# A change to a kernel

A Trainium2 kernel in raw Bass. Each change is traced through the code before it is run; then its result is given, and at the end why.

## The inputs

From the reference program:

~~~python
D_MODEL = 2048
BATCH = 1
SEQ = 256
DEPTH = 1
MIX_WIDTH = D_MODEL
GROUP_DIM = 128
CONV_WIDTH = MIX_WIDTH // 2
GM_WIDTH = MIX_WIDTH - CONV_WIDTH
CONV_GROUPS = CONV_WIDTH // GROUP_DIM
GM_HEADS = GM_WIDTH // GROUP_DIM
CONV_K = 3
CHUNK = 128
D_FF = 256 * math.ceil(8 * D_MODEL / 3 / 256)
N_MEM = 256
XA_HEADS = 4
XA_HEAD_DIM = D_MODEL // XA_HEADS
IN_COLS = 3 * CONV_WIDTH + 2 * GM_WIDTH
EPS = 1e-6
kernel_name = "hybrid_conv_gmlp_macaron_xattn"
_drawn_inputs = setup_inputs
def setup_inputs(seed: int = 0) -> dict:
    key = jax.random.key(seed)
    ks = jax.random.split(key, 32)
    f32 = jnp.float32
    def w(k, shape, fan_in):
        return jax.random.normal(k, shape, f32) * (fan_in ** -0.5)
    def gain(k, shape):
        return 1.0 + 0.1 * jax.random.normal(k, shape, f32)
    L = DEPTH
    return {
        "x": jax.random.normal(ks[0], (BATCH, SEQ, D_MODEL), f32),
        "mem": jax.random.normal(ks[1], (BATCH, N_MEM, D_MODEL), f32),
        "g_ffn1": gain(ks[2], (L, D_MODEL)),
        "w_ffn1_in": w(ks[3], (L, D_MODEL, 2 * D_FF), D_MODEL),
        "w_ffn1_out": w(ks[4], (L, D_FF, D_MODEL), D_FF),
        "g_mix": gain(ks[5], (L, D_MODEL)),
        "w_mix_in": w(ks[6], (L, D_MODEL, IN_COLS), D_MODEL),
        "conv_w": w(ks[7], (L, CONV_K, CONV_WIDTH), CONV_K),
        "conv_b": 0.01 * jax.random.normal(ks[8], (L, CONV_WIDTH), f32),
        "g_gm_v": gain(ks[9], (L, GM_WIDTH)),
        "w_spatial": w(ks[10], (L, GM_HEADS, CHUNK, CHUNK), CHUNK),
        "b_spatial": 1.0 + 0.1 * jax.random.normal(ks[11], (L, GM_HEADS, CHUNK), f32),
        "w_mix_out": w(ks[12], (L, MIX_WIDTH, D_MODEL), MIX_WIDTH),
        "g_xattn": gain(ks[13], (L, D_MODEL)),
        "g_mem": gain(ks[14], (L, D_MODEL)),
        "w_xq": w(ks[15], (L, D_MODEL, D_MODEL), D_MODEL),
        "w_xk": w(ks[16], (L, D_MODEL, D_MODEL), D_MODEL),
        "w_xv": w(ks[17], (L, D_MODEL, D_MODEL), D_MODEL),
        "w_xo": w(ks[18], (L, D_MODEL, D_MODEL), D_MODEL),
        "g_ffn2": gain(ks[19], (L, D_MODEL)),
        "w_ffn2_in": w(ks[20], (L, D_MODEL, 2 * D_FF), D_MODEL),
        "w_ffn2_out": w(ks[21], (L, D_FF, D_MODEL), D_FF),
        "g_final": gain(ks[22], (D_MODEL,)),
    }
def setup_inputs(seed=0):
    import zlib
    import numpy as np
    out = dict(_drawn_inputs(seed))
    spreads = {}
    factors = {'conv_b': 8.0, 'g_xattn': 8.0, 'g_mem': 5.592, 'g_ffn2': 7.575}
    for name, (base, spread) in spreads.items():
        noise = np.random.default_rng([zlib.crc32(name.encode()), seed]).standard_normal(out[name].shape)
        drawn = base * np.exp(spread * noise) if base else spread * noise
        out[name] = __import__('jax').numpy.asarray(drawn.astype(out[name].dtype))
    for name, factor in factors.items():
        out[name] = (out[name] * factor).astype(out[name].dtype)
    return out
~~~

## The kernel

This version passes the check below. Parts that the changes do not touch are left out, as marked.

~~~python
from contextlib import ExitStack
import concourse.bass as bass
from concourse import mybir
ALU = mybir.AluOpType
ACT = mybir.ActivationFunctionType
AX_X = mybir.AxisListType.X
F32 = mybir.dt.float32
F32R = mybir.dt.float32r
P = 128
TOK = 2
SEQ = TOK * P
Q = 32
BLK = 512
GW = 2 * BLK
SETW = 4 * BLK
RAW = 4
RING = 4
LATE = 13
EPS = 1e-6
XA_HEADS = 4
X_PARTS = ((0, 2), (2, 4), (4, 8), (8, 12), (12, 16))
def starts(steps):
    at, n = {}, 0
    for name, k in steps:
        at[name] = n
        n += k
    return at
def build(nc, x, mem, g_ffn1, w_ffn1_in, w_ffn1_out, g_mix, w_mix_in, conv_w, conv_b, g_gm_v, w_spatial, b_spatial,
          w_mix_out, g_xattn, g_mem, w_xq, w_xk, w_xv, w_xo, g_ffn2, w_ffn2_in, w_ffn2_out, g_final, out):
    D = x.shape[2]
    KD = D // P
    FF = w_ffn1_out.shape[1]
    KF = FF // P
    FG = FF // BLK
    HEADS = w_spatial.shape[1]
    HALF = GW // P
    HD = D // XA_HEADS
    DT = HD // P
    SCALE = float(HD) ** -0.5
    assert KD % RING == 0 and KF % RING == 0 and FG % 2 == 1 and D == 2 * GW and HEADS == HALF
    groups = [(f"ffn1_in{g}", KD) for g in range(FG)] + [("ffn1_out0", KF), ("ffn1_out1", KF)]
    groups += [(n, KD) for n in ("C", "H", "B", "V", "U", "mix_out0", "mix_out1", "q0", "q1", "k0", "k1", "v0", "v1",
                                 "xo0", "xo1")]
    groups += [(f"ffn2_in{g}", KD) for g in range(FG)] + [("ffn2_out0", KF), ("ffn2_out1", KF)]
    UNIT0 = starts(groups)
    UNITS = dict(groups)
    SET = {name: i % 2 for i, (name, _) in enumerate(groups)}
    def done(group):
        return UNIT0[group] + UNITS[group]
    f1 = [(f"ffn1_in{g}", 2) for g in range(FG)]
    f2 = [(f"ffn2_in{g}", 2) for g in range(FG)]
    TURN = starts([("x0", 4), ("x1", 4)] + f1 + [("ffn1_out0", 4), ("ffn1_out1", 4), ("H", 4), ("B", 4),
                  ("U", 4), ("mix_out0", 4), ("mix_out1", 4), ("q0", 4), ("q1", 4),
                  ("k0", 4), ("p0", 2), ("k1", 4), ("p1", 2), ("xo0", 4), ("xo1", 4)] + f2)
    HI = starts([("x0", 4), ("x1", 4)] + f1 + [("ffn1_out0", 4), ("ffn1_out1", 4), ("U", 4), ("mix_out0", 4),
                ("mix_out1", 4), ("q0", 4), ("q1", 4), ("k0", 4), ("p0", 2), ("k1", 4),
                ("p1", 2), ("pv0", 4), ("pv1", 4), ("xo0", 4), ("xo1", 4)] + f2)
    TAKEN = starts([("x0", 4), ("x1", 4)] + f1 + [("ffn1_out0", 4), ("ffn1_out1", 4), ("U", 4),
                   ("mix_out0", 4), ("mix_out1", 4), ("q0", 4), ("q1", 4), ("k0", 4),
                   ("p0", 2), ("k1", 4), ("p1", 2), ("pv0", 4), ("pv1", 4), ("xo0", 4), ("xo1", 4)] + f2)
    STAGED = starts([(f"ffn1_in{g}", 2) for g in range(FG)] + [(n, 2) for n in (
        "ffn1_out0", "ffn1_out1", "H", "B", "U", "mix_out0", "mix_out1", "q0", "q1", "k0", "k1", "xo0", "xo1")]
        + [(f"ffn2_in{g}", 2) for g in range(FG)] + [("ffn2_out0", 2), ("ffn2_out1", 2 * TOK)])
    SQUARED = starts([(n, 2) for n in ("x0", "x1", "ffn1_out0", "ffn1_out1", "mix_out0", "mix_out1", "mem0", "mem1",
                                       "xo0", "xo1", "ffn2_out0")] + [("ffn2_out1", 2 * TOK)])
    NORM = starts([(n, 1) for n in ("x", "ffn1", "v", "mix", "mem", "xo", "final0", "final1")])
    BASE = (nc.sbuf_base + 31) // 32 * 32
    KB = 1024
    PITCH = 256
    place = {"at": BASE}
    def lane(at, to):
        return at + (to - at) % PITCH
    def put(name, shape, dt, at=None):
        size = 4
        for s in shape[1:]:
            size *= s
        if at is None:
            at = place["at"]
            place["at"] = at + (size + 31) // 32 * 32
        return nc.alloc_sbuf_tensor_at(name, shape, dt, offset=at)
    h = put("h", [P, TOK, D], F32)
    LANE = place["at"] % PITCH
    xT_hi = put("xT_hi", [P, KD, SEQ], F32R)
    xT_lo = put("xT_lo", [P, KD, SEQ], F32R)
    raw = put("raw", [P, RAW, GW], F32)
    w_hi = put("w_hi", [P, RING, GW], F32R)
    w_lo = put("w_lo", [P, RING, GW], F32R)
    stage = put("stage", [P, TOK, GW], F32)
    scratch = put("scratch", [P, GW], F32)
    ident = put("ident", [P, P], F32)
    rows = put("rows", [P, P], F32)
    cols = put("cols", [P, P], F32)
    ssq = put("ssq", [P, 2, TOK], F32)
    ssq_end = put("ssq_end", [P, TOK, 2], F32)
    ms_part = put("ms_part", [P, TOK], F32)
    rstd = put("rstd", [P, TOK], F32)
    rstd_mem = put("rstd_mem", [P, TOK], F32)
    rstd_v = put("rstd_v", [P, TOK * HEADS], F32)
    ssv = put("ssv", [P, TOK * HEADS], F32)
    small = put("small", [P, 4, TOK * HEADS], F32)
    smax = put("smax", [P, 4], F32)
    nbias = put("nbias", [P, 4], F32)
    rsum = put("rsum", [P, 4], F32)
    rinv = put("rinv", [P, 4], F32)
    extra = lane(place["at"], LANE)
    g_v = put("g_v", [P, GW], F32, at=extra)
    ws = put("ws", [P, HEADS, P], F32, at=extra + 4 * KB)
    pT_hi = put("pT_hi", [P, XA_HEADS * 2, SEQ], F32R, at=extra)
    g_fin = put("g_fin", [P, D], F32, at=extra)
    big = extra + 8 * KB
    hidT_hi = put("hidT_hi", [P, KF, SEQ], F32R, at=big)
    hidT_lo = put("hidT_lo", [P, KF, SEQ], F32R, at=big + KF * KB)
    yT_hi = put("yT_hi", [P, KD, SEQ], F32R, at=big)
    yT_lo = put("yT_lo", [P, KD, SEQ], F32R, at=big + 16 * KB)
# ... lines 115 to 120 left out
    v_buf = put("v_buf", [P, TOK, GW], F32, at=big + 56 * KB)
    wsT = put("wsT", [P, HEADS, P], F32, at=big + 64 * KB)
    sg = put("sg", [P, TOK, GW], F32, at=big + 80 * KB)
    mem_nat = put("mem_nat", [P, TOK, D], F32, at=big + 64 * KB)
# ... lines 125 to 128 left out
    kT_hi, kT_lo = xT_hi, xT_lo
    assert big + 2 * KF * KB <= nc.sbuf_usable_end
    vectors = [("g_ffn1", g_ffn1[0], KD), ("g_mix", g_mix[0], KD), ("g_xattn", g_xattn[0], KD), ("g_mem", g_mem[0], KD),
               ("g_ffn2", g_ffn2[0], KD), ("conv_w", conv_w[0].rearrange("k c -> (k c)"), 3 * HALF),
               ("conv_b", conv_b[0], HALF), ("b_spatial", b_spatial[0].rearrange("h t -> (h t)"), HEADS)]
    ROW = starts([(n, k) for n, _, k in vectors])
    NROWS = sum(k for _, _, k in vectors)
    def col(name, k):
        return cols[:, ROW[name] + k:ROW[name] + k + 1]
    with ExitStack() as ctx:
        def sem(name):
            return ctx.enter_context(nc.semaphore(name))
        ps = ctx.enter_context(nc.psum_tensor("ps", [P, 2 * SETW], F32))
        def bank(s, c0, n):
            return ps[:, s * SETW + c0:s * SETW + c0 + n]
        raw_loaded = [sem(f"raw_loaded{i}") for i in range(RAW)]
        hi_ready = sem("hi_ready")
        lo_ready = sem("lo_ready")
        unit_used = sem("unit_used")
        staged = sem("staged")
        turned = sem("turned")
# ... lines 150 to 196 left out
        out_stored = sem("out_stored")
        block = ctx.enter_context(nc.Block())
        def ffn_in_src(w, col0):
            v = w[0].rearrange("(k p) (s n) -> k p s n", p=P, s=2)
            return lambda k: v[k][:, :, bass.ds(col0, BLK)]
        def cols_src(w, col0):
            v = w[0].rearrange("(k p) n -> k p n", p=P)
            return lambda k: v[k][:, col0:col0 + GW]
        @block.sync
        def _(sp):
            def load_units(src, unit0, n, k0=0):
                for k in range(k0, n):
                    dst = raw[:, k % RAW, :]
                    if len(src(k).shape) == 3:
                        dst = dst.rearrange("p (s n) -> p s n", s=2)
                    if not (isinstance(unit0, int) and unit0 + k < RAW):
                        sp.wait_ge(lo_ready, unit0 + (k - RAW + 1))
                    sp.dma_start(dst, src(k)).then_inc(raw_loaded[k % RAW], 16)
            def load_ffn_in(f, w, k0=0):
                u0 = UNIT0[f"ffn{f}_in0"]
                load_units(ffn_in_src(w, 0), u0, KD, k0)
                with sp.Fori(0, FG // 2) as i:
                    for j in range(2):
                        load_units(ffn_in_src(w, i * GW + (1 + j) * BLK), i * (2 * KD) + (u0 + (1 + j) * KD), KD)
            def load_pair(name, w, n):
                for c in range(2):
                    load_units(cols_src(w, c * GW), UNIT0[f"{name}{c}"], n)
            xv = x[0].rearrange("(t p) n -> p t n", p=P)
            first = ffn_in_src(w_ffn1_in, 0)
            def load_x(i):
                part = slice(X_PARTS[i][0] * P, X_PARTS[i][1] * P)
                sp.dma_start(h[:, :, part], xv[:, :, part]).then_inc(x_loaded[i], 16)
            load_x(0)
            load_units(first, 0, 1)
            load_x(1)
            load_units(first, 0, 2, 1)
            load_x(2)
            load_units(first, 0, 4, 2)
            load_x(3)
            load_x(4)
            load_ffn_in(1, w_ffn1_in, RAW)
            load_pair("ffn1_out", w_ffn1_out, KF)
            for name, c in (("C", 1), ("H", 2), ("B", 0), ("V", 4), ("U", 3)):
                load_units(cols_src(w_mix_in, c * GW), UNIT0[name], KD)
            sp.wait_ge(gated, 4)
            sp.dma_start(mem_nat[:, :, :], mem[0].rearrange("(t p) n -> p t n", p=P)).then_inc(mem_loaded, 16)
            load_pair("mix_out", w_mix_out, KD)
            load_pair("q", w_xq, KD)
            load_pair("k", w_xk, KD)
            load_pair("v", w_xv, KD)
            load_pair("xo", w_xo, KD)
            sp.wait_ge(pv_done, 8)
            sp.dma_start(g_fin[:, :], g_final.partition_broadcast(P)).then_inc(gfin_loaded, 16)
            load_ffn_in(2, w_ffn2_in)
            load_pair("ffn2_out", w_ffn2_out, KF)
            ov = out[0].rearrange("(t p) n -> p t n", p=P)
            for c in range(2):
                sp.wait_ge(out_ready[c], 1)
                sp.dma_start(ov[:, 0, c * GW:(c + 1) * GW], h[:, 0, c * GW:(c + 1) * GW]).then_inc(out_stored, 16)
            for c in (0, 1, 3, 2):
                sp.wait_ge(end_ready[c], 1)
                sp.dma_start(ov[:, 1, c * BLK:(c + 1) * BLK], h[:, 1, c * BLK:(c + 1) * BLK]).then_inc(out_stored, 16)
            sp.wait_ge(out_stored, 16 * 6)
        @block.gpsimd
        def _(pool):
            pool.memset(ident[:, :], 0.0).then_inc(ident_zero, 1)
            pool.wait_ge(ident_zero, 1)
            pool.affine_select(out=ident[:, :], in_=ident[:, :], compare_op=ALU.not_equal, fill=1.0, base=0,
                               pattern=[[-1, P]], channel_multiplier=1).then_inc(ident_ready, 1)
            pool.wait_ge(ws_loaded, 16)
            pool.affine_select(out=ws[:, :, :], in_=ws[:, :, :], compare_op=ALU.is_ge, fill=0.0, base=0,
                               pattern=[[0, HEADS], [-1, P]], channel_multiplier=1).then_inc(ws_masked, 1)
        @block.scalar
        def _(act):
            def hi_units(unit0, k0, k1):
                for k in range(k0, k1):
                    act.wait_ge(raw_loaded[k % RAW], unit0 * (16 // RAW) + 16 * (k // RAW + 1))
                    if not (isinstance(unit0, int) and unit0 + k < RING):
                        act.wait_ge(unit_used, unit0 + (k - RING + 1))
                    nc.scalar.activation(w_hi[:, k % RING, :], raw[:, k % RAW, :], ACT.Copy).then_inc(hi_ready, 1)
            def hi_scaled(dst, k0, g, s, name, b0=0, b1=4):
                for b in range(b0, b1):
                    act.wait_ge(turned, TURN[name] + b + 1)
                    for j in range(2):
                        k = 2 * b + j
                        ins = nc.scalar.activation(dst[:, k0 + k, :], bank(s, k * SEQ, SEQ), ACT.Copy, scale=col(g, k0 + k))
                    ins.then_inc(hi_taken, 1)
            def hi_mem(c, k0, k1):
                act.wait_ge(mem_turned, c + 1)
                for k in range(c * HALF + k0, c * HALF + k1):
                    nc.scalar.activation(memT_hi[:, k, :], memT_nat[:, k, :], ACT.Copy,
                                         scale=col("g_mem", k)).then_inc(mem_hi, 1)
            def hi_plain(dst, k0, s, banks, ready, first, b0=0):
                for b in range(banks):
                    act.wait_ge(ready, first + b + 1)
                    nc.scalar.activation(dst[:, bass.ds(k0 + 2 * b, 2), :].rearrange("p k t -> p (k t)"),
                                         bank(s, (b0 + b) * BLK, BLK), ACT.Copy).then_inc(hi_taken, 1)
            def squares(src, c, name):
                for t in range(TOK):
                    if SQUARED[name] + t > 0:
                        act.wait_ge(squared, SQUARED[name] + t)
                    nc.scalar.activation(scratch[:, :], src[:, t, c * GW:(c + 1) * GW], ACT.Square,
                                         accum_out=ssq[:, c, t:t + 1]).then_inc(squared, 1)
            def root(norm, n):
                act.wait_ge(ms_ready, NORM[norm] + 1)
                nc.scalar.activation(small[:, 1, 0:n], small[:, 0, 0:n], ACT.Sqrt).then_inc(root_ready, 1)
            def silu(s, used):
                act.wait_ge(unit_used, used)
                for t in range(TOK):
                    nc.scalar.activation(scratch[:, t * BLK:(t + 1) * BLK], bank(s, t * GW, BLK), ACT.Silu,
                                         scale=rstd[:, t:t + 1]).then_inc(silu_ready, 1)
            def resid(name, c, dst, g, first, half, at=8):
                hi_units(first, 0, 4)
                act.wait_ge(staged, STAGED[name] + TOK)
                squares(h, c, name)
                hi_units(first, 4, at)
                hi_scaled(dst, c * HALF, g, half, name)
            def resid_turned(name, c, dst, g, first, half):
                hi_units(first, 0, 4)
                act.wait_ge(staged, STAGED[name] + TOK)
                squares(h, c, name)
                hi_units(first, 4, 7)
                hi_scaled(dst, c * HALF, g, half, name, 0, 2)
                hi_units(first, 7, 12)
                hi_scaled(dst, c * HALF, g, half, name, 2, 4)
            def ffn_in(f, norm):
                u0 = UNIT0[f"ffn{f}_in0"]
                act.wait_ge(rstd_ready, NORM[norm] + 1)
                with act.Fori(0, FG // 2) as i:
                    for j in range(2):
                        unit0 = i * (2 * KD) + (u0 + (1 + j) * KD)
                        hi_units(unit0, 0, 4)
                        silu(j, unit0)
                        hi_units(unit0, 4, 11)
                        hi_plain(hidT_hi, i * 8 + 4 * j, j, 2, turned, i * 4 + (TURN[f"ffn{f}_in0"] + 2 * j))
                        hi_units(unit0, 11, KD)
            def ffn_out(f):
                last = f"ffn{f}_in{FG - 1}"
                u0 = UNIT0[f"ffn{f}_out0"]
                hi_units(u0, 0, 4)
                silu(SET[last], u0)
                hi_units(u0, 4, 11)
                hi_plain(hidT_hi, 4 * (FG - 1), SET[last], 2, turned, TURN[last])
                hi_units(u0, 11, KF)
            def load_rows(name, v, k, landed):
                act.dma_start(rows[ROW[name]:ROW[name] + k, :], v.rearrange("(r c) -> r c", c=P)).then_inc(landed, 16)
            load_rows(*vectors[0], gain_loaded)
            act.wait_ge(ident_ready, 1)
            nc.scalar.activation(small[:, 3, 0:1], ident[:, 0:1], ACT.Copy)
            act.wait_ge(cols_ready, 1)
            hi_scaled(xT_hi, 0, "g_ffn1", 1, "x0", 0, 1)
            act.wait_ge(raw_loaded[0], 16)
            nc.scalar.activation(w_hi[:, 0, 0:BLK], raw[:, 0, 0:BLK], ACT.Copy).then_inc(first_half, 1)
            nc.scalar.activation(w_hi[:, 0, BLK:GW], raw[:, 0, BLK:GW], ACT.Copy).then_inc(hi_ready, 1)
            hi_units(0, 1, 2)
            hi_scaled(xT_hi, 0, "g_ffn1", 1, "x0", 1, 2)
# ... lines 353 to 374 left out
            resid("ffn1_out0", 0, xT_hi, "g_mix", u, SET["ffn1_out0"], LATE)
            hi_units(u, LATE, KF)
            u = UNIT0["C"]
            resid_turned("ffn1_out1", 1, xT_hi, "g_mix", u, SET["ffn1_out1"])
# ... lines 379 to 382 left out
            hi_units(u, 0, 4)
            act.wait_ge(unit_used, done("C"))
            act.wait_ge(rstd_ready, NORM["ffn1"] + 1)
            for t in range(TOK):
                nc.scalar.activation(c_buf[:, t, :], bank(SET["C"], t * GW, GW), ACT.Copy,
                                     scale=rstd[:, t:t + 1]).then_inc(c_taken, 1)
            hi_units(u, 4, KD)
            u = UNIT0["B"]
            hi_units(u, 0, LATE)
            for b in range(4):
                act.wait_ge(turned, TURN["H"] + b + 1)
                nc.scalar.activation(zT[:, 2 * b:2 * b + 2, :].rearrange("p k t -> p (k t)"), bank(SET["H"], b * BLK, BLK),
                                     ACT.Copy)
                for k in (2 * b, 2 * b + 1):
                    nc.scalar.activation(convT[:, k, :], bank(SET["H"], k * SEQ, SEQ), ACT.Identity,
# ... lines 398 to 401 left out
            act.wait_ge(yc_product, 1)
            nc.scalar.activation(yT_hi[:, 0:HALF, :], convT[:, :, :], ACT.Copy).then_inc(yc_hi, 1)
            hi_units(u, LATE + 1, KD)
            u = UNIT0["U"]
            hi_units(u, 0, 4)
            act.wait_ge(unit_used, done("V"))
            for t in range(TOK):
                nc.scalar.activation(v_buf[:, t, :], bank(SET["V"], t * GW, GW), ACT.Copy,
# ... lines 410 to 469 left out
            for pair, running in enumerate(("v1", "xo0")):
                u = UNIT0[running]
                s = SET[f"v{pair}"]
                hi_units(u, 0, 4)
                act.wait_ge(unit_used, done(f"v{pair}"))
                act.wait_ge(rstd_ready, NORM["mem"] + 1)
                for t in range(TOK):
                    nc.scalar.activation(v_hi[:, t, :], bank(s, t * GW, GW), ACT.Copy,
                                         scale=rstd_mem[:, t:t + 1]).then_inc(v_rounded, 1)
                hi_units(u, 4, 9)
# ... lines 480 to 494 left out
            squares(h, 0, "ffn2_out0")
            hi_units(u, 4, KF)
            def end_square(n):
                act.wait_ge(staged, STAGED["ffn2_out1"] + n + 1)
                act.wait_ge(squared, SQUARED["ffn2_out1"] + n)
                nc.scalar.activation(scratch[:, 0:BLK], h[:, n // 2, GW + n % 2 * BLK:GW + (n % 2 + 1) * BLK], ACT.Square,
                                     accum_out=ssq_end[:, n // 2, n % 2:n % 2 + 1]).then_inc(squared, 1)
# ... lines 502 to 506 left out
            act.wait_ge(rstd_ready, NORM["final0"] + 1)
            nc.scalar.activation(h[:, 0, GW:D], stage[:, 0, :], ACT.Copy, scale=rstd[:, 0:1]).then_inc(out_ready[1], 1)
            end_square(3)
            root("final1", 1)
            act.wait_ge(rstd_ready, NORM["final1"] + 1)
            nc.scalar.activation(h[:, 1, BLK:GW], h[:, 1, BLK:GW], ACT.Copy, scale=rstd[:, 1:2]).then_inc(end_ready[1], 1)
            act.wait_ge(gained, TOK + 3)
            nc.scalar.activation(h[:, 1, GW:GW + BLK], stage[:, 1, 0:BLK], ACT.Copy,
                                 scale=rstd[:, 1:2]).then_inc(end_ready[2], 1)
        @block.vector
        def _(dve):
            steps = [0]
            def chain(ins):
                ins.then_inc(dve_step, 1)
                steps[0] += 1
                dve.wait_ge(dve_step, steps[0])
            def lo_units(unit0, k0, k1):
                for k in range(k0, k1):
                    dve.wait_ge(hi_ready, unit0 + (k + 1))
                    nc.vector.tensor_tensor(w_lo[:, k % RING, :], raw[:, k % RAW, :], w_hi[:, k % RING, :].bitcast(F32),
                                            ALU.subtract).then_inc(lo_ready, 1)
            def lo_scaled(dst, hi, k0, g, s, name, b0=0, b1=4):
                for b in range(b0, b1):
                    dve.wait_ge(hi_taken, HI[name] + b + 1)
                    for j in range(2):
                        k = 2 * b + j
                        ins = nc.vector.scalar_tensor_tensor(out=dst[:, k0 + k, :], in0=bank(s, k * SEQ, SEQ),
                                                             scalar=col(g, k0 + k), in1=hi[:, k0 + k, :].bitcast(F32),
                                                             op0=ALU.mult, op1=ALU.subtract)
                    ins.then_inc(taken, 1)
            def lo_plain(dst, hi, k0, s, banks, first, b0=0):
                for b in range(banks):
                    dve.wait_ge(hi_taken, first + b + 1)
                    nc.vector.tensor_tensor(dst[:, bass.ds(k0 + 2 * b, 2), :].rearrange("p k t -> p (k t)"),
                                            bank(s, (b0 + b) * BLK, BLK),
                                            hi[:, bass.ds(k0 + 2 * b, 2), :].rearrange("p k t -> p (k t)").bitcast(F32),
                                            ALU.subtract).then_inc(taken, 1)
            def norm(name, total, count, res):
                ms, rt, inv, t = (small[:, i, 0:res.shape[1]] for i in range(4))
                if isinstance(total, tuple):
                    chain(nc.vector.tensor_tensor(t, total[0], total[1], ALU.add))
                    total = t
# ... lines 549 to 556 left out
            def add_resid(name, c, coef):
                dve.wait_ge(unit_used, done(name))
                for t in range(TOK):
                    hs = h[:, t, c * GW:(c + 1) * GW]
                    nc.vector.scalar_tensor_tensor(out=hs, in0=bank(SET[name], t * GW, GW), scalar=coef, in1=hs,
                                                   op0=ALU.mult, op1=ALU.add).then_inc(staged, 1)
            def resid(name, c, coef, g, first, by_dve=False):
                lo_units(first, 0, 4)
                add_resid(name, c, coef)
                if by_dve:
                    turn_between(name, h[:, :, c * GW:(c + 1) * GW], first)
                else:
                    lo_units(first, 4, 8)
                lo_scaled(xT_lo, xT_hi, c * HALF, g, SET[name], name)
            def turn_blocks(src, s, tiles, n0, n1, tile0=0):
                dst = bank(s, tile0 * SEQ, tiles * SEQ).rearrange("p (k t b) -> p t k b", t=TOK, b=P)
                src = src.rearrange("p t (k c) -> p t k c", c=P)
                for n in range(n0, n1):
                    q, j = n // 4, n % 4
                    ins = nc.vector.transpose(dst[j * Q:(j + 1) * Q, :, :, q * Q:(q + 1) * Q],
                                              src[q * Q:(q + 1) * Q, :, :, j * Q:(j + 1) * Q])
                    if n == 15:
                        ins.then_inc(turned, tiles // 2)
            def turn_sbuf(dst, src, landed, n0, n1):
                dst = dst.rearrange("p k (t b) -> p t k b", t=TOK)
                src = src.rearrange("p t (k c) -> p t k c", c=P)
                for n in range(n0, n1):
                    q, j = n // 4, n % 4
                    ins = nc.vector.transpose(dst[j * Q:(j + 1) * Q, :, :, q * Q:(q + 1) * Q],
                                              src[q * Q:(q + 1) * Q, :, :, j * Q:(j + 1) * Q])
                    if n == 15:
                        ins.then_inc(landed, 1)
            def turn_mem(c, u, k0, i0, i1):
                for i in range(i0, i1):
                    turn_sbuf(memT_nat[:, c * HALF:(c + 1) * HALF, :], mem_nat[:, :, c * GW:(c + 1) * GW], mem_turned,
                              2 * i, 2 * i + 2)
                    lo_units(u, k0 + i - i0, k0 + i - i0 + 1)
            def lo_mem(c, k0, k1):
                for k in range(c * HALF + k0, c * HALF + k1):
                    dve.wait_ge(mem_hi, k + 1)
                    nc.vector.scalar_tensor_tensor(out=memT_lo[:, k, :], in0=memT_nat[:, k, :], scalar=col("g_mem", k),
                                                   in1=memT_hi[:, k, :].bitcast(F32), op0=ALU.mult,
                                                   op1=ALU.subtract).then_inc(mem_split, 1)
            def resid_turned(name, c, coef, g, u):
                lo_units(u, 0, 3)
                add_resid(name, c, coef)
                lo_units(u, 3, 4)
                src = h[:, :, c * GW:(c + 1) * GW]
                dve.wait_ge(staged, STAGED[name] + TOK)
                turn_blocks(src[:, :, 0:BLK], SET[name], HALF // 2, 0, 4)
                lo_units(u, 4, 5)
                turn_blocks(src[:, :, 0:BLK], SET[name], HALF // 2, 4, 8)
                lo_units(u, 5, 6)
                turn_blocks(src[:, :, 0:BLK], SET[name], HALF // 2, 8, 16)
                lo_units(u, 6, 7)
                lo_scaled(xT_lo, xT_hi, c * HALF, g, SET[name], name, 0, 2)
                lo_units(u, 7, 8)
                for i in range(4):
                    turn_blocks(src[:, :, BLK:GW], SET[name], HALF // 2, 4 * i, 4 * i + 4, HALF // 2)
                    lo_units(u, 8 + i, 9 + i)
                lo_scaled(xT_lo, xT_hi, c * HALF, g, SET[name], name, 2, 4)
                lo_units(u, 12, 14)
            def turn_between(name, src, u):
                lo_units(u, 4, 5)
                dve.wait_ge(staged, STAGED[name] + TOK)
                for i in range(8):
                    turn_blocks(src, SET[name], HALF, 2 * i, 2 * i + 2)
                    lo_units(u, 5 + i, 6 + i)
            def gate(s, silus):
                for t in range(TOK):
                    dve.wait_ge(silu_ready, silus + t + 1)
                    nc.vector.scalar_tensor_tensor(out=stage[:, t, 0:BLK], in0=bank(s, t * GW + BLK, BLK),
                                                   scalar=rstd[:, t:t + 1], in1=scratch[:, t * BLK:(t + 1) * BLK],
                                                   op0=ALU.mult, op1=ALU.mult).then_inc(staged, 1)
            def ffn_in(f):
                u0 = UNIT0[f"ffn{f}_in0"]
                s0 = (f - 1) * 2 * FG
                with dve.Fori(0, FG // 2) as i:
                    for j in range(2):
                        unit0 = i * (2 * KD) + (u0 + (1 + j) * KD)
                        lo_units(unit0, 0, 4)
                        gate(j, i * 4 + (s0 + 2 * j))
                        lo_units(unit0, 4, 5)
                        dve.wait_ge(staged, i * 4 + (STAGED[f"ffn{f}_in0"] + 2 * j + TOK))
                        for q in range(4):
                            turn_blocks(stage[:, :, 0:BLK], j, BLK // P, 4 * q, 4 * q + 4)
                            lo_units(unit0, 5 + q, 6 + q)
                        lo_units(unit0, 9, 11)
                        lo_plain(hidT_lo, hidT_hi, i * 8 + 4 * j, j, 2, i * 4 + (HI[f"ffn{f}_in0"] + 2 * j))
                        lo_units(unit0, 11, KD)
            def ffn_out(f):
                last = f"ffn{f}_in{FG - 1}"
                u0 = UNIT0[f"ffn{f}_out0"]
                lo_units(u0, 0, 4)
                gate(SET[last], (f - 1) * 2 * FG + 2 * (FG - 1))
                lo_units(u0, 4, 5)
                dve.wait_ge(staged, STAGED[last] + TOK)
# ... lines 654 to 656 left out
                lo_units(u0, 9, 11)
                lo_plain(hidT_lo, hidT_hi, 4 * (FG - 1), SET[last], 2, HI[last])
                lo_units(u0, 11, KF)
            def scaled(name, scale):
                dve.wait_ge(unit_used, done(name))
                for t in range(TOK):
                    nc.vector.tensor_scalar(stage[:, t, :], bank(SET[name], t * GW, GW), scale[:, t:t + 1], None,
                                            ALU.mult).then_inc(staged, 1)
# ... lines 665 to 690 left out
            resid("ffn1_out0", 0, 0.5, "g_mix", u, by_dve=True)
            lo_units(u, LATE, KF)
            u = UNIT0["C"]
            resid_turned("ffn1_out1", 1, 0.5, "g_mix", u)
# ... lines 695 to 709 left out
            lo_units(u, 0, 4)
            dve.wait_ge(unit_used, done("H"))
            for t in range(TOK):
                dve.wait_ge(c_taken, t + 1)
# ... lines 714 to 751 left out
            lo_units(u, 0, 4)
            dve.wait_ge(unit_used, done("U"))
            dve.wait_ge(sg_ready, HEADS)
            for t in range(TOK):
                nc.vector.scalar_tensor_tensor(out=stage[:, t, :], in0=bank(SET["U"], t * GW, GW), scalar=rstd[:, t:t + 1],
# ... lines 757 to 859 left out
            chain(nc.vector.tensor_scalar(ms_part[:, :], ssq[:, 0, :], 1.0 / D, EPS, ALU.mult, ALU.add))
            lo_units(u, 8, KF)
            def end_add(n):
                hs = h[:, n // 2, GW + n % 2 * BLK:GW + (n % 2 + 1) * BLK]
                dve.wait_ge(last_block, n + 1)
                nc.vector.scalar_tensor_tensor(out=hs, in0=bank(SET["ffn2_out1"], n * BLK, BLK), scalar=0.5, in1=hs,
                                               op0=ALU.mult, op1=ALU.add).then_inc(staged, 1)
            def end_gain(n):
                dve.wait_ge(staged, STAGED["ffn2_out1"] + n + 1)
                nc.vector.tensor_tensor(stage[:, n // 2, n % 2 * BLK:(n % 2 + 1) * BLK],
                                        h[:, n // 2, GW + n % 2 * BLK:GW + (n % 2 + 1) * BLK],
                                        g_fin[:, GW + n % 2 * BLK:GW + (n % 2 + 1) * BLK], ALU.mult).then_inc(gained, 1)
            def end_part(t):
                dve.wait_ge(squared, SQUARED["ffn2_out1"] + 2 * t + 1)
                chain(nc.vector.scalar_tensor_tensor(out=ms_part[:, t:t + 1], in0=ssq_end[:, t, 0:1], scalar=1.0 / D,
                                                     in1=ms_part[:, t:t + 1], op0=ALU.mult, op1=ALU.add))
            ms, rt, inv, r = (small[:, i, 0:1] for i in range(4))
            def end_mean(t):
                dve.wait_ge(squared, SQUARED["ffn2_out1"] + 2 * t + 2)
                nc.vector.scalar_tensor_tensor(out=ms, in0=ssq_end[:, t, 1:2], scalar=1.0 / D, in1=ms_part[:, t:t + 1],
                                               op0=ALU.mult, op1=ALU.add).then_inc(ms_ready, 1)
            def end_rstd(t):
                dve.wait_ge(root_ready, NORM[f"final{t}"] + 1)
                chain(nc.vector.reciprocal(inv, rt))
                chain(nc.vector.scalar_tensor_tensor(out=r, in0=inv, scalar=ms, in1=inv, op0=ALU.mult, op1=ALU.mult))
                chain(nc.vector.tensor_scalar(r, r, -0.5, 1.5, ALU.mult, ALU.add))
                nc.vector.tensor_tensor(rstd[:, t:t + 1], inv, r, ALU.mult).then_inc(rstd_ready, 1)
                dve.wait_ge(rstd_ready, NORM[f"final{t}"] + 1)
# ... lines 888 to 904 left out
                                           in1=g_fin[:, GW + BLK:D], op0=ALU.mult, op1=ALU.mult).then_inc(end_ready[3], 1)
        @block.tensor
        def _(pe):
            def mul_units(unit0, n, k0, k1, T_hi, T_lo, s, only=None):
                for k in range(k0, k1):
                    pe.wait_ge(hi_ready, unit0 + (k + 1))
                    for xs, ws_ in ((T_hi, w_hi), (T_lo, w_hi), (T_hi, w_lo)):
                        if ws_ is w_lo:
                            pe.wait_ge(lo_ready, unit0 + (k + 1))
                        for t in range(TOK) if only is None else only[:1]:
                            for b in range(2) if only is None else only[1:]:
                                ins = nc.tensor.matmul(bank(s, t * GW + b * BLK, BLK), xs[:, k, t * P:(t + 1) * P],
                                                       ws_[:, k % RING, b * BLK:(b + 1) * BLK],
                                                       start=(k == 0 and xs is T_hi and ws_ is w_hi),
                                                       stop=(k == n - 1 and ws_ is w_lo))
                    if only is None:
                        ins.then_inc(unit_used, 1)
                    elif k == n - 1:
                        ins.then_inc(last_block, 1)
            def turn(src, s, k1, k0=0):
                for k in range(k0, k1):
                    for t in range(TOK):
                        ins = nc.tensor.transpose(bank(s, k * SEQ + t * P, P), src(k, t), ident[:, :])
                    if k % 2 == 1:
                        ins.then_inc(turned, 1)
            def from_stage(k, t):
                return stage[:, t, k * P:(k + 1) * P]
            def from_half(a, c):
                return lambda k, t: a[:, t, c * GW + k * P:c * GW + (k + 1) * P]
            def group(name, T_hi, T_lo, k0, k1, only=None):
                mul_units(UNIT0[name], UNITS[name], k0, k1, T_hi, T_lo, SET[name], only)
            def mul_split(out, lhs, rhs, first, last):
                for n, (a, b) in enumerate(((0, 0), (0, 1), (1, 0))):
                    ins = nc.tensor.matmul(out, lhs[a], rhs[b], start=first and n == 0, stop=last and n == 2)
                return ins
            def ffn_in(f):
                u0 = UNIT0[f"ffn{f}_in0"]
                with pe.Fori(0, FG // 2) as i:
                    for j in range(2):
                        unit0 = i * (2 * KD) + (u0 + (1 + j) * KD)
                        s = (1 + j) % 2
                        if j == 0:
                            pe.wait_ge(taken, i * 4 + TAKEN[f"ffn{f}_in0"])
                        else:
                            pe.wait_ge(taken, i * 4 + (TAKEN[f"ffn{f}_in0"] + 2))
                        mul_units(unit0, KD, 0, KD, xT_hi, xT_lo, s)
            def ffn_out(f):
                last = f"ffn{f}_in{FG - 1}"
                a, b = f"ffn{f}_out0", f"ffn{f}_out1"
                pe.wait_ge(taken, TAKEN[last])
                group(a, hidT_hi, hidT_lo, 0, KF - 4)
                pe.wait_ge(taken, TAKEN[last] + 2)
                group(a, hidT_hi, hidT_lo, KF - 4, KF)
                if f == 1:
                    group(b, hidT_hi, hidT_lo, 0, KF)
                else:
                    group(b, hidT_hi, hidT_lo, 0, KF - RING)
                    group(b, hidT_hi, hidT_lo, KF - 4, KF - 1, only=(0, 0))
                    group(b, hidT_hi, hidT_lo, KF - 4, KF - 2, only=(0, 1))
                    group(b, hidT_hi, hidT_lo, KF - 1, KF, only=(0, 0))
                    group(b, hidT_hi, hidT_lo, KF - 2, KF, only=(0, 1))
                    group(b, hidT_hi, hidT_lo, KF - 4, KF, only=(1, 0))
                    group(b, hidT_hi, hidT_lo, KF - 4, KF, only=(1, 1))
            def resid(name, c, first, T_hi, T_lo, before):
                pe.wait_ge(taken, before)
                group(first, T_hi, T_lo, 0, 4)
                pe.wait_ge(staged, STAGED[name] + TOK)
                turn(from_half(h, c), SET[name], HALF)
                group(first, T_hi, T_lo, 4, 8)
            def warm(n):
                for _ in range(n):
                    nc.tensor.transpose(bank(0, BLK, P), ident[:, :], ident[:, :])
            def first_pass(k, xs, ws_, blocks):
                for b in blocks:
                    for t in range(TOK):
                        ins = nc.tensor.matmul(bank(0, t * GW + b * BLK, BLK), xs[:, k, t * P:(t + 1) * P],
                                               ws_[:, k % RING, b * BLK:(b + 1) * BLK],
                                               start=(k == 0 and xs is xT_hi and ws_ is w_hi), stop=False)
                return ins
            assert SET["ffn1_in0"] == 0
            pe.wait_ge(ident_ready, 1)
            warm(6)
# ... lines 987 to 994 left out
            for k in range(2):
                if k == 0:
                    pe.wait_ge(first_half, 1)
                    first_pass(k, xT_hi, w_hi, (0,))
                    pe.wait_ge(hi_ready, 1)
                    first_pass(k, xT_hi, w_hi, (1,))
                else:
                    pe.wait_ge(hi_ready, 2)
                    first_pass(k, xT_hi, w_hi, (0, 1))
                pe.wait_ge(taken, TAKEN["x0"] + 1)
                first_pass(k, xT_lo, w_hi, (0, 1))
                pe.wait_ge(x_loaded[k + 1], 16)
                turn(from_half(h, 0), 1, X_PARTS[k + 1][1], X_PARTS[k + 1][0])
                pe.wait_ge(lo_ready, k + 1)
                first_pass(k, xT_hi, w_lo, (0, 1)).then_inc(unit_used, 1)
            pe.wait_ge(taken, TAKEN["x0"] + 2)
            group("ffn1_in0", xT_hi, xT_lo, 2, 4)
# ... lines 1012 to 1046 left out
            group("U", xT_hi, xT_lo, 10, KD)
            pe.wait_ge(sg_ready, HEADS)
            pe.wait_ge(yc_ready, 1)
            group("mix_out0", yT_hi, yT_lo, 0, 4)
# ... lines 1051 to 1060 left out
            def scores(pair):
                pe.wait_ge(taken, TAKEN[f"k{pair}"] + 4)
                for j in range(4):
                    for d in range(DT):
                        k = pair * HALF + (j // 2) * DT + d
                        tok = slice((j % 2) * P, (j % 2 + 1) * P)
                        ins = mul_split(bank(SET[f"k{pair}"], j * SEQ, SEQ), (qT_hi[:, k, tok], qT_lo[:, k, tok]),
                                        (kT_hi[:, k, :], kT_lo[:, k, :]), d == 0, d == DT - 1)
                ins.then_inc(scored, 1)
            def turn_probs(pair):
                pe.wait_ge(probs_ready, pair + 1)
                for hd in range(2):
                    for m in range(2):
                        for t in range(TOK):
                            at = (hd * 2 + t) * SEQ + m * P
                            ins = nc.tensor.transpose(bank(SET[f"k{pair}"], GW + (hd * 2 + m) * SEQ + t * P, P),
                                                      scratch[:, at:at + P], ident[:, :])
                    ins.then_inc(turned, 1)
            def attend(pair):
                pe.wait_ge(v_split, TOK * (pair + 1))
                pe.wait_ge(taken, TAKEN[f"p{pair}"] + 2)
                for d in range(2 * DT):
                    for m in range(2):
                        dc = slice(d * P, (d + 1) * P)
                        tile = 4 * pair + 2 * (d // DT) + m
                        ins = mul_split(bank(SET[f"v{pair}"], d * SEQ, SEQ), (v_hi[:, m, dc], v_lo[:, m, dc]),
                                        (pT_hi[:, tile, :], pT_lo[:, tile, :]), m == 0, m == 1)
                    if d % 2 == 1:
                        ins.then_inc(pv_done, 1)
# ... lines 1090 to 1121 left out
_INS = ["x", "mem", "g_ffn1", "w_ffn1_in", "w_ffn1_out", "g_mix", "w_mix_in", "conv_w", "conv_b", "g_gm_v", "w_spatial",
        "b_spatial", "w_mix_out", "g_xattn", "g_mem", "w_xq", "w_xk", "w_xv", "w_xo", "g_ffn2", "w_ffn2_in",
        "w_ffn2_out", "g_final"]
def kernel(**inputs):
# ... lines 1126 to 1130 left out
    for name in _INS:
        a = np.ascontiguousarray(inputs[name])
        arrays[f"in_{name}"] = a
        args.append(nc.dram_tensor(f"in_{name}", a.shape, mybir.dt.from_np(a.dtype), kind="ExternalInput").ap())
    shape = arrays["in_x"].shape
    args.append(nc.dram_tensor("out_0", shape, F32, kind="ExternalOutput").ap())
# ... lines 1137 to 1140 left out
~~~

## The check

Each version is built for the chip and then run in the instruction-level simulator with its race detector on. The run must end, and the outputs must be finite and agree with the reference within bounds. A version can fail by a data race, a semaphore race, a deadlock, NaN or inf, wrong values, a read of memory that it has not written, or a refusal by the build. The simulator fills memory that was never written with NaN and refuses most reads of bytes that still belong to an earlier tile. The race detector takes semaphore waits and drains, with what follows from them, as order. Queue order serves between TensorE's matmuls and transposes, except in the row-tile case below; on another engine it does not order a compute instruction's write after an earlier compute instruction's read, whatever the distance. It also counts as data races, when nothing orders them, two engines on one PSUM bank and 32-partition quadrant, reads included; two matmuls from different row tiles of one tiling mode into one bank and quadrant; and two Pool instructions in which different Q7 cores both read or both write the same 16 partitions, the cores being counted from each operand's start partition. A wait on an engine's compute instruction covers its earlier compute instructions. Most reads of SBUF or PSUM bytes last written under another tensor's name are refused, padding included.

## Change 1, to the kernel above

~~~diff
--- before.py
+++ after.py
@@ -13,8 +13,8 @@
 BLK = 512
 GW = 2 * BLK
 SETW = 4 * BLK
-RAW = 4
-RING = 4
+RAW = 7
+RING = 5
 LATE = 13
 EPS = 1e-6
 XA_HEADS = 4
@@ -37,7 +37,7 @@
     HD = D // XA_HEADS
     DT = HD // P
     SCALE = float(HD) ** -0.5
-    assert KD % RING == 0 and KF % RING == 0 and FG % 2 == 1 and D == 2 * GW and HEADS == HALF
+    assert FG % 2 == 1 and D == 2 * GW and HEADS == HALF
     groups = [(f"ffn1_in{g}", KD) for g in range(FG)] + [("ffn1_out0", KF), ("ffn1_out1", KF)]
     groups += [(n, KD) for n in ("C", "H", "B", "V", "U", "mix_out0", "mix_out1", "q0", "q1", "k0", "k1", "v0", "v1",
                                  "xo0", "xo1")]
@@ -82,9 +82,10 @@
     LANE = place["at"] % PITCH
     xT_hi = put("xT_hi", [P, KD, SEQ], F32R)
     xT_lo = put("xT_lo", [P, KD, SEQ], F32R)
+    loads = lane(place["at"], LANE)
     raw = put("raw", [P, RAW, GW], F32)
+    w_lo = put("w_lo", [P, RAW, GW], F32R, at=loads)
     w_hi = put("w_hi", [P, RING, GW], F32R)
-    w_lo = put("w_lo", [P, RING, GW], F32R)
     stage = put("stage", [P, TOK, GW], F32)
     scratch = put("scratch", [P, GW], F32)
     ident = put("ident", [P, P], F32)
@@ -206,16 +207,17 @@
         def _(sp):
             def load_units(src, unit0, n, k0=0):
                 for k in range(k0, n):
-                    dst = raw[:, k % RAW, :]
+                    u = unit0 + k
+                    dst = raw[:, u % RAW, :]
                     if len(src(k).shape) == 3:
                         dst = dst.rearrange("p (s n) -> p s n", s=2)
-                    if not (isinstance(unit0, int) and unit0 + k < RAW):
-                        sp.wait_ge(lo_ready, unit0 + (k - RAW + 1))
-                    sp.dma_start(dst, src(k)).then_inc(raw_loaded[k % RAW], 16)
+                    if u >= RAW:
+                        sp.wait_ge(unit_used, u - RAW + 1)
+                    sp.dma_start(dst, src(k)).then_inc(raw_loaded[u % RAW], 16)
             def load_ffn_in(f, w, k0=0):
                 u0 = UNIT0[f"ffn{f}_in0"]
                 load_units(ffn_in_src(w, 0), u0, KD, k0)
-                with sp.Fori(0, FG // 2) as i:
+                for i in range(FG // 2):
                     for j in range(2):
                         load_units(ffn_in_src(w, i * GW + (1 + j) * BLK), i * (2 * KD) + (u0 + (1 + j) * KD), KD)
             def load_pair(name, w, n):
@@ -270,10 +272,11 @@
         def _(act):
             def hi_units(unit0, k0, k1):
                 for k in range(k0, k1):
-                    act.wait_ge(raw_loaded[k % RAW], unit0 * (16 // RAW) + 16 * (k // RAW + 1))
-                    if not (isinstance(unit0, int) and unit0 + k < RING):
-                        act.wait_ge(unit_used, unit0 + (k - RING + 1))
-                    nc.scalar.activation(w_hi[:, k % RING, :], raw[:, k % RAW, :], ACT.Copy).then_inc(hi_ready, 1)
+                    u = unit0 + k
+                    act.wait_ge(raw_loaded[u % RAW], 16 * (u // RAW + 1))
+                    if u >= RING:
+                        act.wait_ge(unit_used, u - RING + 1)
+                    nc.scalar.activation(w_hi[:, u % RING, :], raw[:, u % RAW, :], ACT.Copy).then_inc(hi_ready, 1)
             def hi_scaled(dst, k0, g, s, name, b0=0, b1=4):
                 for b in range(b0, b1):
                     act.wait_ge(turned, TURN[name] + b + 1)
@@ -322,7 +325,7 @@
             def ffn_in(f, norm):
                 u0 = UNIT0[f"ffn{f}_in0"]
                 act.wait_ge(rstd_ready, NORM[norm] + 1)
-                with act.Fori(0, FG // 2) as i:
+                for i in range(FG // 2):
                     for j in range(2):
                         unit0 = i * (2 * KD) + (u0 + (1 + j) * KD)
                         hi_units(unit0, 0, 4)
@@ -522,8 +525,9 @@
                 dve.wait_ge(dve_step, steps[0])
             def lo_units(unit0, k0, k1):
                 for k in range(k0, k1):
-                    dve.wait_ge(hi_ready, unit0 + (k + 1))
-                    nc.vector.tensor_tensor(w_lo[:, k % RING, :], raw[:, k % RAW, :], w_hi[:, k % RING, :].bitcast(F32),
+                    u = unit0 + k
+                    dve.wait_ge(hi_ready, u + 1)
+                    nc.vector.tensor_tensor(w_lo[:, u % RAW, :], raw[:, u % RAW, :], w_hi[:, u % RING, :].bitcast(F32),
                                             ALU.subtract).then_inc(lo_ready, 1)
             def lo_scaled(dst, hi, k0, g, s, name, b0=0, b1=4):
                 for b in range(b0, b1):
@@ -631,7 +635,7 @@
             def ffn_in(f):
                 u0 = UNIT0[f"ffn{f}_in0"]
                 s0 = (f - 1) * 2 * FG
-                with dve.Fori(0, FG // 2) as i:
+                for i in range(FG // 2):
                     for j in range(2):
                         unit0 = i * (2 * KD) + (u0 + (1 + j) * KD)
                         lo_units(unit0, 0, 4)
@@ -914,7 +918,8 @@
                         for t in range(TOK) if only is None else only[:1]:
                             for b in range(2) if only is None else only[1:]:
                                 ins = nc.tensor.matmul(bank(s, t * GW + b * BLK, BLK), xs[:, k, t * P:(t + 1) * P],
-                                                       ws_[:, k % RING, b * BLK:(b + 1) * BLK],
+                                                       ws_[:, (unit0 + k) % (RING if ws_ is w_hi else RAW),
+                                                           b * BLK:(b + 1) * BLK],
                                                        start=(k == 0 and xs is T_hi and ws_ is w_hi),
                                                        stop=(k == n - 1 and ws_ is w_lo))
                     if only is None:
@@ -939,7 +944,7 @@
                 return ins
             def ffn_in(f):
                 u0 = UNIT0[f"ffn{f}_in0"]
-                with pe.Fori(0, FG // 2) as i:
+                for i in range(FG // 2):
                     for j in range(2):
                         unit0 = i * (2 * KD) + (u0 + (1 + j) * KD)
                         s = (1 + j) % 2
@@ -958,7 +963,7 @@
                 if f == 1:
                     group(b, hidT_hi, hidT_lo, 0, KF)
                 else:
-                    group(b, hidT_hi, hidT_lo, 0, KF - RING)
+                    group(b, hidT_hi, hidT_lo, 0, KF - 4)
                     group(b, hidT_hi, hidT_lo, KF - 4, KF - 1, only=(0, 0))
                     group(b, hidT_hi, hidT_lo, KF - 4, KF - 2, only=(0, 1))
                     group(b, hidT_hi, hidT_lo, KF - 1, KF, only=(0, 0))
~~~

### Trace

1. Hunks in the diff's order.
- Constants: `RAW` 4 to 7, `RING` 4 to 5. They size `raw`, `w_lo`, `w_hi` and the `raw_loaded` list.
- Assert: the two `% RING` terms are dropped.
- Allocation: `w_lo` becomes `[P, RAW, GW]` placed `at=loads`, which is computed just before `raw` is put.
- `load_units`: slot and semaphore are `u % RAW` with `u = unit0 + k`. The wait changes from `lo_ready` to `unit_used`.
- `load_ffn_in`: `sp.Fori` becomes a Python loop.
- `hi_units`: slots `u % RING` and `u % RAW`, raw count `16 * (u // RAW + 1)`.
- ACT `ffn_in`: unrolled.
- `lo_units`: writes `w_lo[:, u % RAW, :]`.
- DVE `ffn_in`: unrolled.
- `mul_units`: the slot depends on which weight buffer is read.
- PE `ffn_in`: unrolled.
- `ffn_out`: `KF - RING` becomes `KF - 4`.

2. Sizes. D_FF = 256 * ceil(21.33) = 5632, so FG = 11, KF = 44, KD = 16. Total units: 176 + 88 + 240 + 176 + 88 = 768. SBUF before: raw 16 KiB + w_hi 16 + w_lo 16 = 48 KiB. After: raw 28 + w_hi 20 = 48 KiB, since a `put` with `at` does not advance `place["at"]`. The total is unchanged, so `big` and its assert are unchanged.

3. Does `w_lo` coincide with `raw`? `LANE` is the address after `h`; `xT_hi` and `xT_lo` add 16384 bytes each, multiples of 256. So `lane(place["at"], LANE)` adds 0, and `loads` is the start of `raw`. Both are 7 * 4096 bytes per partition, so slot u % 7 of one is slot u % 7 of the other.

4. Is the overlay ordered, and read under the right name? For unit u the DMA writes `raw`, and ACT reads it after its `raw_loaded` wait. DVE waits `hi_ready` u + 1, so ACT's read is finished; it then reads `raw` and writes the same addresses as `w_lo`. The subtraction is element for element on exactly coinciding operands. A two-tensor operation has no 2-port mode on this engine, so the split-halves hazard that the Trainium skill (VectorE: DVE Perf Modes) describes for partly overlapping single-source operations does not arise. PE waits `lo_ready` u + 1 before reading `w_lo`. The next DMA into the slot is unit u + 7, behind `sp.wait_ge(unit_used, u - RAW + 1)`, which there means unit u's matmuls are complete. That closes the race and the name question for the steady state.

5. Is `w_hi` safe with five slots? Unit u overwrites unit u - 5 after `unit_used >= u - 4`. That count means units 0 to u - 5 are finished by PE, which waited `lo_ready` for them, so DVE's read of the old slot is ordered too. `first_pass` uses `k % RING` for k = 0 and 1 on both buffers. With modulus 5 or 7 those are slots 0 and 1, which agrees.

6. Do the last units starve, since `only=` matmuls do not increment `unit_used`? Four units (764 to 767) are not counted, so the count ends at 764. ACT for u = 767 needs 763; SP for u = 767 needs 761. Both are reachable. `KF - 4` = 40 keeps the partition of `ffn2_out1` that `KF - RING` gave when RING was 4.

7. First loads, by hand. SP issues `load_units(first, 0, 1)`: unit 0. Then `load_units(first, 0, 2, 1)`: unit 1. Then `load_units(first, 0, 4, 2)`: units 2 and 3. All have u < 7, so they have no wait. `raw_loaded[0..3]` each reach 16.

8. The next weight load is the unchanged line `load_ffn_in(1, w_ffn1_in, RAW)`. The third argument is `k0`, passed on as `load_units(ffn_in_src(w, 0), u0, KD, k0)` with u0 = 0. With RAW = 4 it continued at unit 4. Now RAW = 7, so `range(7, 16)` starts at unit 7. Who loads units 4, 5 and 6 of `ffn1_in0`? The SP block is printed whole between these calls, with only `load_x(3)` and `load_x(4)` in between, and the sole increments of `raw_loaded` printed are in `load_units`. No line loads them.

9. Following the consequence. SP goes on: unit 7 waits `unit_used >= 1`, slot 0; unit 8 waits 2; unit 9 waits 3; unit 10 waits 4, slot 3. Unit 11 maps to slot 11 % 7 = 4 and waits `unit_used >= 5`.
ACT for unit 4 executes `act.wait_ge(raw_loaded[4], 16)`. The only load that could raise `raw_loaded[4]` next is unit 11, queued behind `unit_used >= 5`.
`unit_used` reaches 5 only when PE finishes unit 4. `mul_units` for k = 4 first does `pe.wait_ge(hi_ready, 5)`, and `hi_ready` 5 comes from ACT's activation for unit 4.
So SP waits on PE, PE waits on ACT, and ACT waits on SP. The cycle holds on any timing.

10. Could a left-out line break it? Lines 353 to 374 on ACT and 1012 to 1046 on PE hold the remainder of `ffn1_in0` and are not shown. The printed SP program has no gap, so no unseen load on that queue exists. Nothing on the ACT side that is printed issues weight loads; its DMA is `load_rows`, which lands in `rows`. The verdict rests on the printed SP text.

11. Does anything fail earlier? Up to unit 3 the raw slots are distinct and loaded once. The reuse of slot 0 by unit 7 is behind `unit_used` 1, incremented by `first_pass(k, xT_hi, w_lo, (0, 1)).then_inc(unit_used, 1)`, after PE read `w_lo` slot 0. The waits on `raw_loaded[0]` for 16 were passed before the second 16 could be issued, so no mixed increments meet one wait. No never-written slot is read, because ACT stops at its wait instead of reading `raw[:, 4, :]`. No output is reached.

12. The unrolled loops. With Python integers, `i * (2 * KD) + (u0 + (1 + j) * KD)` gives 16 and 32 on the first trip (`i` = 0), 80 and 96 for `i` = 2, and 144 and 160 on the last: continuous numbering on all four engines. `bass.ds(col0, BLK)` and the waits accept integers, as calls elsewhere in this kernel do. Three more semaphores for `raw_loaded` stay small against the 256 on the core, of which some are reserved. The build has no evident reason to refuse.

13. Weighing. The overlay, ring moduli, tail counts and space all close. One fault is certain on every schedule: the start index `RAW` skips units 4 to 6, so ACT waits for ever on `raw_loaded[4]` while SP waits on `unit_used` 5. The forecast is a deadlock early in the first feed-forward group.

Verdict before the run: it deadlocks (chance of passing: 3 in 100).

### Result

The version deadlocked.

~~~text
DeadlockException: Deadlock detected!
simulate(): machine quiescent with 54 timeline(s) still parked — deadlock:
  core 0 I-114: parked on SemWait { wait: SyncWait { sync_type: semaphore, id: 109, ant_name: Some("unit_used"), wait_mode: sem_ge_imm, wait_value: Some(5), wait_reg: None }, receive_overhead_ns: 0 }
  core 0 I-1652: parked on SemWait { wait: SyncWait { sync_type: semaphore, id: 130, ant_name: Some("ws_loaded"), wait_mode: sem_ge_imm, wait_value: Some(16), wait_reg: None }, receive_overhead_ns: 35 }
  core 0 I-1681: parked on SemWait { wait: SyncWait { sync_type: semaphore, id: 104, ant_name: Some("raw_loaded4"), wait_mode: sem_ge_imm, wait_value: Some(16), wait_reg: None }, receive_overhead_ns: 8 }
  core 0 I-4474: parked on SemWait { wait: SyncWait { sync_type: semaphore, id: 107, ant_name: Some("hi_ready"), wait_mode: sem_ge_imm, wait_value: Some(5), wait_reg: None }, receive_overhead_ns: 7 }
[cut]
~~~

## Trying a fix

Step 8 found it: `load_ffn_in(1, w_ffn1_in, RAW)` now skips units 4 to 6. The message matches: `raw_loaded4` at 16 (ACT, unit 4), `unit_used` at 5 (the load of unit 11), `hi_ready` at 5 (PE, unit 4). The rest is cut.

~~~diff
--- before.py
+++ after.py
@@ -237,5 +237,5 @@
             load_x(3)
             load_x(4)
-            load_ffn_in(1, w_ffn1_in, RAW)
+            load_ffn_in(1, w_ffn1_in, 4)
             load_pair("ffn1_out", w_ffn1_out, KF)
             for name, c in (("C", 1), ("H", 2), ("B", 0), ("V", 4), ("U", 3)):
~~~

The three explicit calls issue units 0 to 3, so a start of 4 makes the load sequence continuous. Units 4 to 6 have fresh slots and need no wait; unit 7 waits for unit 0's matmuls. No space total or semaphore threshold changes. The remaining risk is a later fault that the early deadlock hid, in the overlay of `w_lo` on `raw` or in a left-out line, but the printed order closes both reuses. Chance of passing: 88 in 100.

The patched version passed the check.

The run confirms that units 4 to 6 were the gap and that the overlay and both ring depths pass in the simulator; it was not run on a chip. The patch cures the fault, adds no wait, gives up no part of the change, and no other printed start index needs mending. "(PE, unit 4)" is not supported: the message names no engine. If the instructions are numbered block by block in the printed order, as the other three numbers suggest, I-4474 more likely marks DVE's wait in `lo_units` for unit 4. PE's wait for the same count follows from the code in `mul_units`.

## Why change 1 failed

The deciding rule comes from the code: every unit that ACT waits for must have been loaded, so each range of loads has to begin where the one before it ended. Before the change `RAW` was 4, which happened to equal the number of units that the literal-numbered calls load.

A chip would be harmed too. The semaphore waits are part of the program, and the hang page of the Trainium skill names unsatisfiable waits as a cause of hangs.

The trace in hindsight. The forecast was right. Step 8 decided it by reading an unedited call with the new constant, and step 9 closed the cycle.

Step 10 could not see the ACT and PE lines for the rest of `ffn1_in0`, and step 12 judged the build without a run; the deadlock shows that the build succeeded. The patched version, which differs only in the start index, settles in the simulator the doubts about overlaying `w_lo` on `raw`, five `w_hi` slots, the uncounted tail units and the space.

To carry over. When a ring's depth constant changes, search every remaining use of its name, including unedited calls. Check that a start index written with it still continues where the literal-numbered loads stopped.
